# A change to a kernel

A Trainium2 kernel in raw Bass. Each change is traced through the code before it is run; then its result is given, and at the end why.

## The inputs

From the reference program:

~~~python
D_MODEL = 1024
BATCH = 1
SEQ = 256
DEPTH = 2
N_MIXERS = 2
SSM_GROUP = 16
SSM_GROUPS = D_MODEL // SSM_GROUP
SSM_STATE = 64
ATTN_HEADS = 8
ATTN_HD = D_MODEL // ATTN_HEADS // 2
Q_BLOCK = 128
REL_BUCKETS = 32
REL_MAX_EXACT = REL_BUCKETS // 2
REL_MAX_DIST = 128
D_FF = 2816
N_EXPERTS = 8
TOP_K = 2
RMS_EPS = 1e-6
N_SSM_LAYERS = (DEPTH + 1) // 2
N_ATTN_LAYERS = DEPTH // 2
N_DENSE_LAYERS = (DEPTH + 1) // 2
N_MOE_LAYERS = DEPTH // 2
kernel_name = "hybrid_s5_diffattn_moe_trunk"
_drawn_inputs = setup_inputs
def setup_inputs(seed: int = 0) -> dict:
    key = jax.random.key(seed)
    ks = jax.random.split(key, 24)
    nrm = jax.random.normal
    D, G, P, C, F, E = D_MODEL, SSM_GROUPS, SSM_STATE, SSM_GROUP, D_FF, N_EXPERTS
    NA, NB, ND, NM = N_SSM_LAYERS, N_ATTN_LAYERS, N_DENSE_LAYERS, N_MOE_LAYERS
    a_im0 = jnp.pi * jnp.arange(P, dtype=jnp.float32)
    return {
        "x": nrm(ks[0], (BATCH, SEQ, D), jnp.float32),
        "norm_mix_g": 1.0 + 0.01 * nrm(ks[1], (DEPTH, D)),
        "norm_ffn_g": 1.0 + 0.01 * nrm(ks[2], (DEPTH, D)),
        "final_norm_g": 1.0 + 0.01 * nrm(ks[3], (D,)),
        "ssm_a_re": -0.5 + 0.01 * nrm(ks[4], (NA, G, P)),
        "ssm_a_im": a_im0 + 0.01 * nrm(ks[5], (NA, G, P)),
        "ssm_log_dt": jax.random.uniform(ks[6], (NA, G), minval=math.log(1e-3), maxval=math.log(1e-1)),
        "ssm_b_re": nrm(ks[7], (NA, G, P, C)) * (2 * C) ** -0.5,
        "ssm_b_im": nrm(ks[8], (NA, G, P, C)) * (2 * C) ** -0.5,
        "ssm_c_re": nrm(ks[9], (NA, G, C, P)) * (2 * P) ** -0.5,
        "ssm_c_im": nrm(ks[10], (NA, G, C, P)) * (2 * P) ** -0.5,
        "ssm_d": nrm(ks[11], (NA, D)),
        "ssm_w_glu": nrm(ks[12], (NA, D, 2 * D)) * D ** -0.5,
        "attn_w_qkv": nrm(ks[13], (NB, D, 3 * D)) * D ** -0.5,
        "attn_lambda_q1": 0.1 * nrm(ks[14], (NB, ATTN_HD)),
        "attn_lambda_k1": 0.1 * nrm(ks[15], (NB, ATTN_HD)),
        "attn_lambda_q2": 0.1 * nrm(ks[16], (NB, ATTN_HD)),
        "attn_lambda_k2": 0.1 * nrm(ks[17], (NB, ATTN_HD)),
        "attn_subln_g": 1.0 + 0.01 * nrm(ks[18], (NB, 2 * ATTN_HD)),
        "attn_w_o": nrm(ks[19], (NB, D, D)) * D ** -0.5,
        "rel_bias": 0.5 * nrm(ks[20], (REL_BUCKETS, ATTN_HEADS)),
        "ffn_w_gate_up": nrm(ks[21], (ND, D, 2 * F)) * D ** -0.5,
        "ffn_w_down": nrm(ks[22], (ND, F, D)) * F ** -0.5,
        "moe_router": nrm(jax.random.fold_in(ks[23], 0), (NM, D, E)) * D ** -0.5,
        "moe_w_gate_up": nrm(jax.random.fold_in(ks[23], 1), (NM, E, D, 2 * F)) * D ** -0.5,
        "moe_w_down": nrm(jax.random.fold_in(ks[23], 2), (NM, E, F, D)) * F ** -0.5,
    }
def setup_inputs(seed=0):
    import zlib
    import numpy as np
    out = dict(_drawn_inputs(seed))
    spreads = {}
    factors = {'norm_mix_g': 5.277,
     'final_norm_g': 36.128,
     'ssm_a_re': 64.0,
     'attn_lambda_q1': 5.042,
     'attn_subln_g': 27.02,
     'norm_ffn_g': 2.949}
    for name, (base, spread) in spreads.items():
        noise = np.random.default_rng([zlib.crc32(name.encode()), seed]).standard_normal(out[name].shape)
        drawn = base * np.exp(spread * noise) if base else spread * noise
        out[name] = __import__('jax').numpy.asarray(drawn.astype(out[name].dtype))
    for name, factor in factors.items():
        out[name] = (out[name] * factor).astype(out[name].dtype)
    return out
~~~

## The kernel

This version passes the check below. Parts that the changes do not touch are left out, as marked.

~~~python
import math
from contextlib import ExitStack
import concourse.bass as bass
from concourse import mybir
F32 = mybir.dt.float32
F32R = mybir.dt.float32r
I32 = mybir.dt.int32
U32 = mybir.dt.uint32
ALU = mybir.AluOpType
ACT = mybir.ActivationFunctionType
AX = mybir.AxisListType
P = 128
D = 1024
DC = D // P
SEQ = 256
TC = SEQ // P
EPS = 1e-6
BANK = 512
G = 64
C = 16
ST = 64
CH = P // C
NCH = SEQ // CH
# ... lines 24 to 29 stand in the diff
BUCKETS = 32
MAX_EXACT = BUCKETS // 2
MAX_DIST = 128
# ... lines 33 to 43 left out
PART_SLOTS = 6
# ... lines 45 to 49 left out
FIRST_FFN = 2 * GLU_BLOCKS
# ... lines 51 to 72 left out
def trunk(nc, x, norm_mix_g, norm_ffn_g, final_norm_g, ssm_a_re, ssm_a_im, ssm_log_dt, ssm_b_re,
# ... lines 74 to 77 left out
    with ctx:
        def sem(name):
            return ctx.enter_context(nc.semaphore(name))
        def sbuf_in(stack):
            return lambda name, shape, dt=F32: stack.enter_context(nc.sbuf_tensor(name, shape, dt))
        sb = sbuf_in(ctx)
        x_res = sb("x_res", [P, TC, D])
        ident = sb("ident", [P, P])
        ones = sb("ones", [P, P])
        upto = sb("upto", [P, P])
        slot_no = sb("slot_no", [P, P])
        gain_rows = sb("gain_rows", [3 * DC, P])
# ... lines 90 to 96 stand in the diff
        pT = sbuf_in(beside)("pT", [P, 2, 3 * P])
        beside.close()
        final_gain = sbuf_in(beside)("final_gain", [P, D])
        beside.close()
        hT_hi = sb("hT_hi", [P, DC, SEQ], F32R)
        hT_lo = sb("hT_lo", [P, DC, SEQ], F32R)
        raw = [None] * RAW_SLOTS
        EARLY = 2
        for r in range(EARLY):
# ... lines 106 to 139 stand in the diff
            raw[r] = sb(f"raw{r}", [P, TILE])
        hi = [sb(f"hi{k}", [P, PART], F32R) for k in range(PART_SLOTS)]
        lo = [sb(f"lo{k}", [P, PART], F32R) for k in range(PART_SLOTS)]
# ... lines 143 to 180 left out
        def bank(b, n=1):
            return ps[:, b * BANK:(b + n) * BANK]
        SCATTER_BANKS = (4, 5, 1, 3)
        rel_scratch = nc.dram_tensor("rel_scratch", [P, H * RELW], F32, kind="Internal")
        x32_in, xres_in = sem("x32_in"), sem("xres_in")
        prep_in, bc_in, b_in, c_in = sem("prep_in"), sem("bc_in"), sem("b_in"), sem("c_in")
        gain_in, const_in = sem("gain_in"), sem("const_in")
        raw_in = [sem(f"raw_in{r}") for r in range(RAW_SLOTS)]
        hi_ready, lo_wide, lo_down, part_used = (
            sem("hi_ready"), sem("lo_wide"), sem("lo_down"), sem("part_used"))
        pool_const, pool_step = sem("pool_const"), sem("pool_step")
        dve_step, act_step = sem("dve_step"), sem("act_step")
# ... lines 193 to 203 stand in the diff
        ms_ready, rms_ready, o_scaled = sem("ms_ready"), sem("rms_ready"), sem("o_scaled")
        sq_done, xn_ready, hT_ps = sem("sq_done"), sem("xn_ready"), sem("hT_ps")
        hT_gained, hi_sides, lo_sides = sem("hT_gained"), sem("hi_sides"), sem("lo_sides")
        silu_done, act_ready = sem("silu_done"), sem("act_ready")
        actT_ps, actT_hi_ready, actT_lo_ready = sem("actT_ps"), sem("actT_hi_ready"), sem("actT_lo_ready")
        ffn_add = sem("ffn_add")
        qkv_sb = sem("qkv_sb")
        table_in, rel_filled, rel_out, bias_in, lam_ready = (
            sem("table_in"), sem("rel_filled"), sem("rel_out"), sem("bias_in"), sem("lam_ready"))
        sc_ps, sc_sb, max_done, exp_done, probs_ready = (
            sem("sc_ps"), sem("sc_sb"), sem("max_done"), sem("exp_done"), sem("probs_ready"))
        pT_ps, pT_sb, o_ps, osq_done, o_sb = sem("pT_ps"), sem("pT_sb"), sem("o_ps"), sem("osq_done"), sem("o_sb")
        oT_ps, oT_gained, wo_add = sem("oT_ps"), sem("oT_gained"), sem("wo_add")
        router_in, logit_ps, top_diff, top_exp, sel_ready, cnt_ps, routed = (
            sem("router_in"), sem("logit_ps"), sem("top_diff"), sem("top_exp"), sem("sel_ready"),
            sem("cnt_ps"), sem("routed"))
        pick_ready, gate_pick_ready, gather_ps, xe_gained, xeT_hi_ready, xeT_lo_ready = (
            sem("pick_ready"), sem("gate_pick_ready"), sem("gather_ps"), sem("xe_gained"),
            sem("xeT_hi_ready"), sem("xeT_lo_ready"))
        pgT_ps, pgT_sb, ye_sb, scat_ps, scat_add = (
            sem("pgT_ps"), sem("pgT_sb"), sem("ye_sb"), sem("scat_ps"), sem("scat_add"))
        final_ready, out_done = sem("final_ready"), sem("out_done")
        CONSTS = 5
# ... lines 227 to 238 left out
        class Pass:
# ... lines 240 to 242 left out
            def add(self, per_pass, n):
# ... lines 244 to 272 left out
        def split_hi(act_e, at, p):
            r, fills, cols = at.raw(p)
            act_e.wait_ge(raw_in[r], fills * 32)
            if at is not Before or p >= PART_SLOTS:
                act_e.wait_ge(part_used, at.parts(p - PART_SLOTS + 1))
            nc.scalar.activation(hi[at.slot(p)][:, :], raw[r][:, cols], ACT.Copy).then_inc(hi_ready, 1)
# ... lines 279 to 285 left out
        def _(sp):
            sp.dma_start(a_raw[:, 0, :, :], ssm_a_re[0].rearrange("(h i) p -> i h p", h=2)).then_inc(prep_in, 16)
            sp.dma_start(a_raw[:, 1, :, :], ssm_a_im[0].rearrange("(h i) p -> i h p", h=2)).then_inc(prep_in, 16)
# ... lines 289 to 294 stand in the diff
                        "g c p -> (g c) p").rearrange("(k r) p -> r k p", r=P)).then_inc(c_in, 16)
            for r, src in enumerate((ssm_b_re, ssm_b_im)):
# ... lines 297 to 304 stand in the diff
            def tile_dst(r, down_tile, halves):
                if down_tile:
                    return raw[r][:, :].rearrange("p (fc n) -> p fc n", fc=2)
# ... lines 308 to 310 left out
            def load_tile(r, src, down_tile, halves):
                dst = tile_dst(r, down_tile, halves)
                for k in range(2):
                    if down_tile or not halves:
                        part = slice(k * dst.shape[1] // 2, (k + 1) * dst.shape[1] // 2)
                        sp.dma_start(dst[:, part, :], src[:, part, :]).then_inc(raw_in[r], 16)
                    else:
                        sp.dma_start(dst[:, :, k, :], src[:, :, k, :]).then_inc(raw_in[r], 16)
# ... lines 319 to 327 left out
            def load_static(n):
# ... lines 329 to 335 left out
                if n < FIRST_FFN:
                    src = halves_src(glu_w, D, n // 2, n % 2)
                elif n < FIRST_QKV:
                    src, down_tile = mixer_src(gu_w, lambda j: dn_w[j], n - FIRST_FFN)
                else:
                    w, m = (qkv_w, n - FIRST_QKV) if n < FIRST_WO else (wo_w, n - FIRST_WO)
                    src = w[:, 4 * (m % 2):4 * (m % 2) + 4, m // 2 * BANK:(m // 2 + 1) * BANK]
# ... lines 343 to 356 stand in the diff
            sp.dma_start(table[:, :, :], rel_bias.rearrange("b h -> (b h)").unsqueeze(0).to_broadcast(
                [P, BUCKETS * H])).then_inc(table_in, 16)
            for k, src in enumerate((attn_lambda_q1, attn_lambda_k1, attn_lambda_q2, attn_lambda_k2)):
                sp.dma_start(lam_in[:, k, :], src.to_broadcast([P, HD])).then_inc(table_in, 16)
# ... lines 361 to 376 left out
            def load_expert_tile(at, e, t):
# ... lines 378 to 384 left out
                src, down_tile = mixer_src(egu_w[bass.ds(e, 1)].rearrange("o p dc n -> (o p) dc n"),
# ... lines 386 to 408 left out
            sp.dma_start(final_gain[:, :], final_norm_g.unsqueeze(0).to_broadcast([P, D])).then_inc(const_in, 16)
# ... lines 410 to 414 left out
        def _(pool):
            n_step = [0]
            def step(ins):
                n_step[0] += 1
                ins.then_inc(pool_step, 1)
                pool.wait_ge(pool_step, n_step[0])
            step(pool.memset(ident[:, :], 0.0))
            pool.affine_select(out=ident[:, :], in_=ident[:, :], compare_op=ALU.not_equal, fill=1.0,
                               base=0, pattern=[[-1, P]], channel_multiplier=1).then_inc(pool_const, 1)
            step(pool.memset(ones[:, :], 1.0))
            pool.affine_select(out=upto[:, :], in_=ones[:, :], compare_op=ALU.is_ge, fill=0.0,
# ... lines 426 to 464 stand in the diff
            for b in range(BUCKETS):
                lo, hi = SEQ - edges[b + 1], SEQ - edges[b]
                ins = pool.tensor_copy(relrow[:, :, lo:hi], table[:, b, :].unsqueeze(2).to_broadcast([P, H, hi - lo]))
            ins.then_inc(rel_filled, 1)
            for n in range(2 * FIRST_FFN, 2 * FIRST_QKV):
                if Before.is_down(n):
# ... lines 471 to 484 left out
        def _(act_e):
            n_step = [0]
            def step(ins):
                n_step[0] += 1
                ins.then_inc(act_step, 1)
                act_e.wait_ge(act_step, n_step[0])
            def activation(*a, **k):
                return nc.scalar.activation(*a, **k)
            n_root = [0]
            def root(ms):
                n_root[0] += 1
                act_e.wait_ge(ms_ready, n_root[0])
                activation(ms, ms, ACT.Sqrt).then_inc(rms_ready, 1)
            act_e.wait_ge(prep_in, 48)
            activation(dt_[:, :], log_dt[:, :], ACT.Exp).then_inc(act_prep, 1)
            act_e.wait_ge(dve_prep, 1)
            activation(prep[:, 1, :], prep[:, 0, :], ACT.Exp).then_inc(act_prep, 1)
            activation(prep[:, 3, :], prep[:, 2, :], ACT.Sin, scale=0.5).then_inc(act_prep, 1)
            activation(prep[:, 4, :], prep[:, 2, :], ACT.Sin).then_inc(act_prep, 1)
            act_e.wait_ge(x32_in, 16)
            for s in range(CH):
                ins = activation(uT[0:NCH, 0:NCH, :].rearrange("p a b -> p (a b)"), x32[:, s, :], ACT.Square,
                                 accum_out=small[0:NCH, s:s + 1])
# ... lines 508 to 519 stand in the diff
                    activation(bt[:, :, :, :].rearrange("p r i s -> p (r i s)")[:, b * BANK:(b + 1) * BANK],
                               bank(b), ACT.Copy).then_inc(bt_sb, 1)
                act_e.wait_ge(xin_ps, q + 1)
                src = bank(4, 2).rearrange("p (r i v n) -> p r i v n", r=2, i=QP, v=2)
                for h in range(2):
                    part = slice(h * ST, (h + 1) * ST)
# ... lines 526 to 551 stand in the diff
                    if p == 3:
                        act_e.wait_ge(part_used, 4 * n + 4)
                        for c in range(TC):
# ... lines 555 to 558 left out
            def squares(ready, value):
                for c in range(TC):
                    act_e.wait_ge(ready, value(c))
                    activation(xn[:, c, :], x_res[:, c, :], ACT.Square,
                               accum_out=small[:, 8 + c:9 + c]).then_inc(sq_done, 1)
                root(small[:, 8:8 + TC])
            n_hT = [0]
            def round_side(side, ps_banks, ready):
                for k in range(2):
                    act_e.wait_ge(ready[0], ready[1](k))
                    activation(side(k), ps_banks(k), ACT.Copy).then_inc(hi_sides, 1)
# ... lines 570 to 576 left out
            def mixer_pass(at, finish):
                for j in range(J + 1):
# ... lines 579 to 590 left out
                    if j < J:
                        for c in range(at.nb):
                            act_e.wait_ge(actT_ps, at.items(at.nb * j + c + 1))
                            activation(actT_hi[:, c, :], bank(2 + c)[:, 0:2 * P], ACT.Copy).then_inc(actT_hi_ready, 1)
# ... lines 595 to 601 left out
            for n in range(QKV_BLOCKS):
# ... lines 603 to 605 left out
                for m in range(4 if n < 4 else TC):
                    if n < 4:
                        o, src = (qT, kT)[n // 2][:, 4 * (n % 2) + m, :], bank(4 * (n % 2) + m)[:, 0:SEQ]
                    else:
                        o, src = v[:, m, (n - 4) * BANK:(n - 3) * BANK], bank(4 * (n % 2) + m)
# ... lines 611 to 672 left out
            for c in range(TC):
                act_e.wait_ge(scat_add, n_pass * (4 * E))
                activation(xn[:, c, :], x_res[:, c, :], ACT.Square,
                           accum_out=small[:, 8 + c:9 + c]).then_inc(sq_done, 1)
            root(small[:, 8:8 + TC])
        @block.vector
        def _(dve):
            n_step = [0]
            def step(ins):
                n_step[0] += 1
                ins.then_inc(dve_step, 1)
                dve.wait_ge(dve_step, n_step[0])
            tt, ts, stt = dve.tensor_tensor, dve.tensor_scalar, dve.scalar_tensor_tensor
            mul, add, sub = ALU.mult, ALU.add, ALU.subtract
            n_rms = [0]
            def inverse_mean(ms, width):
                step(ts(ms, ms, 1.0 / width, EPS, mul, add))
                dve.reciprocal(ms, ms).then_inc(ms_ready, 1)
                n_rms[0] += 1
                dve.wait_ge(rms_ready, n_rms[0])
            dve.wait_ge(prep_in, 48)
            dve.wait_ge(act_prep, 1)
# ... lines 695 to 711 left out
            tt(w(6), w(6), w(7), add).then_inc(dve_prep, 1)
            dve.wait_ge(dve_prep, 1)
            step(dve.reciprocal(w(6), w(6)))
            dve.wait_ge(act_prep, 4)
# ... lines 716 to 722 left out
            step(tt(w(10), w(10), w(12), add))
            step(tt(w(10), w(10), w(6), mul))
            step(tt(w(11), w(9), arf, mul))
# ... lines 726 to 734 stand in the diff
            for n in (1, 2, 4):
                lo, hi = slice(1, n + 1), slice(n + 1, 2 * n + 1)
                t = tmp_v[:, 0:n * PAIRS].rearrange("p (k i) -> p k i", k=n)
                by = lambda r: pw[:, r, n:n + 1, :].to_broadcast([P, n, PAIRS])
# ... lines 739 to 752 left out
            t = tmp_v[:, 0:PAIRS * C].rearrange("p (i c) -> p i c", i=PAIRS)
            step(tt(bb[:, 0, :, :], b_raw[:, 0, :, :], cf(0), mul))
            step(tt(t, b_raw[:, 1, :, :], cf(1), mul))
            step(tt(bb[:, 0, :, :], bb[:, 0, :, :], t, sub))
            step(tt(bb[:, 1, :, :], b_raw[:, 1, :, :], cf(0), mul))
# ... lines 758 to 789 stand in the diff
                dve.wait_ge(gk_re, q + 1)
            out_powers(0)
            out_powers(1)
            dve.memset(state[:, :, :, 0], 0.0)
            dve.wait_ge(xin_sb, 4 * ROUNDS)
            step(dve.tensor_copy(state[:, :, :, 1], xin[:, :, :, 0]))
            prod = tmp_v[:, 0:4 * PAIRS].rearrange("p (o r i) -> p o r i", o=2, r=2)
            for n in range(1, NCH - 1):
                s_n = state[:, :, :, n].unsqueeze(1).to_broadcast([P, 2, 2, PAIRS])
                step(tt(prod, carry[:, :, :, :], s_n, mul))
                step(tt(prod[:, :, 0, :], prod[:, :, 0, :], prod[:, :, 1, :], add))
                ins = tt(state[:, :, :, n + 1], prod[:, :, 0, :], xin[:, :, :, n], add)
# ... lines 802 to 827 stand in the diff
                split_lo(dve, Before, p)
            dve.wait_ge(xres_in, 16)
            for n in range(GLU_BLOCKS):
                for p in range(4):
                    if p == 3:
                        for c in range(TC):
# ... lines 834 to 836 left out
                            tt(x_res[:, c, n * FH:(n + 1) * FH], x_res[:, c, n * FH:(n + 1) * FH], gate[:, c, :],
                               add).then_inc(glu_add, 1)
# ... lines 839 to 841 left out
            def lo_of_side(o, full, rounded):
                n_side[0] += 1
                dve.wait_ge(hi_sides, n_side[0])
                tt(o, full, rounded.bitcast(F32), sub).then_inc(lo_sides, 1)
            def mixer_pass(at, between):
                for j in range(J + 1):
# ... lines 848 to 859 left out
                    if j < J:
                        for c in range(at.nb):
                            dve.wait_ge(actT_hi_ready, at.items(at.nb * j + c + 1))
                            tt(actT_lo[:, c, :], bank(2 + c)[:, 0:2 * P], actT_hi[:, c, :].bitcast(F32),
                               sub).then_inc(actT_lo_ready, 1)
                        between(j)
            def norm():
                k = n_norm[0]
                dve.wait_ge(sq_done, CH + TC * (k + 1))
                inverse_mean(small[:, 8:8 + TC], D)
                for c in range(TC):
                    ts(xn[:, c, :], x_res[:, c, :], small[:, 8 + c:9 + c], None, mul).then_inc(xn_ready, 1)
# ... lines 872 to 962 left out
            logit, top, first, second, sel, comb = (rt[:, :, k, :] for k in (0, 1, 5, 6, 7, 8))
# ... lines 964 to 993 left out
            def gathered(n):
                for k in range(2):
                    dve.wait_ge(gather_ps, 2 * n + (k - 1))
                    o = bank(6 + k).rearrange("p (dc s) -> p dc s", dc=4)
                    tt(o, o, gain[:, 2, 4 * k:4 * k + 4].unsqueeze(2).to_broadcast([P, 4, P]), mul).then_inc(xe_gained, 1)
                for k in range(2):
                    dve.wait_ge(xeT_hi_ready, 2 * n + (k - 1))
                    tt(xeT_lo[:, 4 * k:4 * k + 4, :], bank(6 + k).rearrange("p (dc s) -> p dc s", dc=4),
                       xeT_hi[:, 4 * k:4 * k + 4, :].bitcast(F32), sub).then_inc(xeT_lo_ready, 1)
            def expert(it):
# ... lines 1004 to 1011 left out
                for u, b in enumerate(SCATTER_BANKS):
# ... lines 1013 to 1015 left out
                    tt(o, o, bank(b), add).then_inc(scat_add, 1)
# ... lines 1017 to 1026 left out
            dve.wait_ge(sq_done, CH + TC * 4)
            inverse_mean(small[:, 8:8 + TC], D)
            for c in range(TC):
                stt(xn[:, c, :], x_res[:, c, :], small[:, 8 + c:9 + c], final_gain[:, :], mul, mul).then_inc(final_ready, 1)
        @block.tensor
        def _(pe):
            mm = pe.matmul
            def transpose(o, i, n=P):
                return pe.transpose(o, i, ident[0:n, 0:n])
            pe.wait_ge(pool_const, CONSTS)
            pe.wait_ge(c_in, 64)
            for r in range(2):
                for k in range(4):
                    ins = transpose(bank(4 + r)[:, k * P:(k + 1) * P], c_raw[:, r, k, :, :].rearrange("p h s -> p (h s)"))
# ... lines 1041 to 1048 stand in the diff
            for g in range(G):
                b, k = divmod(g, C)
                ins = transpose(bank(b)[:, k * NCH:(k + 1) * NCH], h32[:, g, :, :].rearrange("n s c -> n (s c)"), NCH)
                if k == C - 1:
                    ins.then_inc(u_ps, 1)
            for q in range(ROUNDS):
                pe.wait_ge(bp_re, q + 1)
                pe.wait_ge(bp_im, q + 1)
                for b in range(4):
                    if q == 0:
                        pe.wait_ge(u_sb, b + 1)
                    else:
# ... lines 1061 to 1067 stand in the diff
                    pe.wait_ge(act_prep, 6)
                else:
                    pe.wait_ge(xin_sb, 4 * q)
                for r in range(2):
                    for i in range(QP):
                        g = q * QP + i
                        at = (r * QP + i) * 2 * NCH
# ... lines 1075 to 1131 stand in the diff
                else:
                    pe.wait_ge(lo_wide, at.wide(p + 1))
                return hi[at.slot(p)], lo[at.slot(p)]
            def split_mm(o, left, right, first, last):
                mm(o, left[0], right[0], start=first, stop=False)
# ... lines 1137 to 1153 left out
            pe.wait_ge(lo_sides, 2 * ROUNDS)
# ... lines 1155 to 1214 left out
            def score_products(h):
# ... lines 1216 to 1219 left out
                for m in range(2):
                    part = slice(m * HD, (m + 1) * HD)
# ... lines 1222 to 1321 left out
~~~

## The check

Each version is built for the chip and then run in the instruction-level simulator with its race detector on. The run must end, and the outputs must be finite and agree with the reference within bounds. A version can fail by a data race, a semaphore race, a deadlock, NaN or inf, wrong values, a read of memory that it has not written, or a refusal by the build. The simulator fills memory that was never written with NaN and refuses most reads of bytes that still belong to an earlier tile.

## Change 1, to the kernel above

~~~diff
--- before.py
+++ after.py
@@ -24,6 +24,7 @@
 PAIRS = G // 2
 QP = 8
 ROUNDS = PAIRS // QP
+POOL_PAIRS = 5
 KP = CH + 1
 H = 8
 HD = 64
@@ -90,7 +91,7 @@
         gain = sb("gain", [P, 3, DC])
         small = sb("small", [P, 64])
         beside = ExitStack()
-        bc32 = sbuf_in(beside)("bc32", [NCH, 2, D])
+        bp = sbuf_in(beside)("bp", [P, 2, 2, QP, CH, C])
         beside.close()
         sc = sbuf_in(beside)("sc", [P, 2, 2, 3 * P])
         probs = sbuf_in(beside)("probs", [P, 2, 3 * P])
@@ -106,34 +107,45 @@
             raw[r] = sb(f"raw{r}", [P, TILE])
         ssm_stack = ExitStack()
         ss = sbuf_in(ssm_stack)
-        h32 = ss("h32", [NCH, G, CH, C])
         a_raw = ss("a_raw", [PAIRS, 2, 2, ST])
         log_dt = ss("log_dt", [PAIRS, 2])
         dt_ = ss("dt_", [PAIRS, 2])
+        gain_raw = ss("gain_raw", [G, CH, C])
+        gain_u = ss("gain_u", [P, G])
+        skip_raw = ss("skip_raw", [PAIRS, 2, C])
+        skip = ss("skip", [2 * C, PAIRS, C])
+        eye2 = ss("eye2", [2 * C, C])
+        zero = ss("zero", [2 * C, BANK], mybir.dt.bfloat16)
         prep = ss("prep", [PAIRS, 14, P])
         coef4 = ss("coef4", [P, 4, PAIRS])
         b_raw = ss("b_raw", [P, 2, PAIRS, C])
-        c_raw = ss("c_raw", [P, 2, 4, 2, ST])
+        c_stack = ExitStack()
+        c_raw = sbuf_in(c_stack)("c_raw", [P, 2, 4, 2, ST])
+        c_stack.close()
+        c_neg = ss("c_neg", [P, 2, PAIRS, C])
         c_q = ss("c_q", [P, 2, PAIRS, C])
         bb = ss("bb", [P, 2, PAIRS, C])
+        bb_diag = ss("bb_diag", [P, 2, PAIRS, 2, C])
         pw = ss("pw", [P, 2, KP, PAIRS])
         pr = ss("pr", [P, 2, CH, PAIRS])
         carry = ss("carry", [P, 2, 2, PAIRS])
         tmp_v = ss("tmp_v", [P, QP * KP * C])
         tmp_p = ss("tmp_p", [P, QP * KP * C])
         uT = ss("uT", [P, G, NCH])
+        bt_stack = ExitStack()
+        bt = sbuf_in(bt_stack)("bt", [P, 2, QP, P])
+        bt_stack.close()
+        y64 = ss("y64", [2 * NCH, 2, CH, P])
+        toep = ss("toep", [P, 2, 2, QP, P])
+        state_diag = ss("state_diag", [P, 2, PAIRS, 2, NCH])
+        x_stack = ExitStack()
+        x32 = sbuf_in(x_stack)("x32", [NCH, CH, D])
+        h32 = sbuf_in(x_stack)("h32", [NCH, G, CH, C])
+        x_stack.close()
+        gk = ss("gk", [P, ROUNDS, 2, QP, KP, C])
         xin = ss("xin", [P, 2, PAIRS, NCH])
         state = ss("state", [P, 2, PAIRS, NCH])
-        kern = ss("kern", [C, 2 * QP, P])
-        toep = ss("toep", [P, 2, 2 * QP, P])
-        x_stack = ExitStack()
-        x32 = sbuf_in(x_stack)("x32", [NCH, CH, D])
-        x_stack.close()
-        bp = ss("bp", [P, 2, QP, CH, C])
-        bt = ss("bt", [P, 2, QP, P])
-        gk = ss("gk", [P, 2, 2, QP, KP, C])
-        y32 = bp[0:NCH, :, :, :, :].rearrange("n r i s c -> n (r i s c)").rearrange(
-            "n (t h d) -> n t h d", t=CH, h=2)
+        kern = ss("kern", [2 * C, 2, QP, P])
         ssm_stack.close()
         xn = sb("xn", [P, TC, D])
         for r in range(EARLY, RAW_SLOTS):
@@ -193,11 +205,13 @@
         pe_prep, act_prep = sem("pe_prep"), sem("act_prep")
         dve_prep, coef_ready = sem("dve_prep"), sem("coef_ready")
         u_ps, u_sb = sem("u_ps"), sem("u_sb")
-        h_ready, hd_ready = sem("h_ready"), sem("hd_ready")
+        h_ready, zeroed = sem("h_ready"), sem("zeroed")
         bp_re, bp_im, bt_ps, bt_sb = sem("bp_re"), sem("bp_im"), sem("bt_ps"), sem("bt_sb")
         xin_ps, xin_sb = sem("xin_ps"), sem("xin_sb")
         gk_re, gk_im, kern_ps, kern_sb = sem("gk_re"), sem("gk_im"), sem("kern_ps"), sem("kern_sb")
-        toep_in, toep_zero = sem("toep_in"), sem("toep_zero")
+        toep_in = [sem(f"toep_in{k}") for k in range(2)]
+        inside_done = sem("inside_done")
+        bb_diag_ready, state_top, state_bottom = sem("bb_diag_ready"), sem("state_top"), sem("state_bottom")
         state_ready, y_ps, y_sb = sem("state_ready"), sem("y_ps"), sem("y_sb")
         yT_ps, gelu_done = sem("yT_ps"), sem("gelu_done")
         glu_sig, glu_add = sem("glu_sig"), sem("glu_add")
@@ -289,6 +303,9 @@
             sp.dma_start(log_dt[:, :], ssm_log_dt[0].rearrange("(h i) -> i h", h=2),
                          allow_slow_non_contiguous=True).then_inc(prep_in, 16)
             sp.dma_start(x32[:, :, :], x[0].rearrange("(n t) d -> n t d", t=CH)).then_inc(x32_in, 16)
+            sp.dma_start(gain_raw[:, :, :], norm_mix_g[0:1, :].rearrange("o (g c) -> g o c", c=C).to_broadcast(
+                [G, CH, C])).then_inc(bc_in, 16)
+            sp.dma_start(skip_raw[:, :, :], ssm_d[0].rearrange("(h i c) -> i h c", h=2, c=C)).then_inc(bc_in, 16)
             for r, src in enumerate((ssm_c_re, ssm_c_im)):
                 for h in range(2):
                     sp.dma_start(c_raw[:, r, :, h, :], src[0][h * PAIRS:(h + 1) * PAIRS].rearrange(
@@ -297,8 +314,6 @@
                 for h in range(2):
                     sp.dma_start(b_raw[h * ST:(h + 1) * ST, r, :, :],
                                  src[0][h * PAIRS:(h + 1) * PAIRS].rearrange("i p c -> p i c")).then_inc(b_in, 16)
-            for k, src in enumerate((norm_mix_g[0:1, :], ssm_d[0:1, :])):
-                sp.dma_start(bc32[:, k, :], src.to_broadcast([NCH, D])).then_inc(bc_in, 16)
             for k, src in enumerate((norm_ffn_g[0], norm_mix_g[1], norm_ffn_g[1])):
                 sp.dma_start(gain_rows[k * DC:(k + 1) * DC, :], src.rearrange("(c p) -> c p", p=P)).then_inc(gain_in, 16)
             sp.dma_start(x_res[:, :, :], x[0].rearrange("(c p) d -> p c d", p=P)).then_inc(xres_in, 16)
@@ -343,14 +358,15 @@
                 load_tile(n % RAW_SLOTS, src, down_tile, halves)
             for n in range(EARLY):
                 load_static(n)
+            sp.wait_ge(zeroed, 1)
             for q in range(ROUNDS):
-                sp.wait_ge(toep_zero, 1)
-                sp.wait_ge(kern_sb, 4 * (q + 1))
+                sp.wait_ge(kern_sb, 2 * (q + 1))
                 if q >= 2:
-                    sp.wait_ge(y_ps, 4 * (q - 1))
+                    sp.wait_ge(inside_done, q - 1)
                 for s in range(CH):
-                    sp.dma_start(toep[s * C:(s + 1) * C, q % 2, :, s * C:P],
-                                 kern[:, :, 0:P - s * C]).then_inc(toep_in, 16)
+                    for h in range(2):
+                        sp.dma_start(toep[s * C:(s + 1) * C, q % 2, h, :, s * C:P],
+                                     kern[h * C:(h + 1) * C, q % 2, :, 0:P - s * C]).then_inc(toep_in[q % 2], 16)
             sp.wait_ge(yT_ps, 4)
             for n in range(EARLY, FIRST_FFN):
                 load_static(n)
@@ -426,39 +442,34 @@
                                base=0, pattern=[[1, P]], channel_multiplier=-1).then_inc(pool_const, 1)
             pool.iota(slot_no[:, :], [[1, P]], base=0, channel_multiplier=0,
                       allow_small_or_imprecise_dtypes=True).then_inc(pool_const, 3)
-            pool.memset(toep[:, :, :, :], 0.0).then_inc(toep_zero, 1)
-            t = tmp_p[:, 0:QP * CH * C].rearrange("p (i s c) -> p i s c", i=QP, s=CH)
+            pool.memset(bb_diag[:, :, :, :, :], 0.0)
+            pool.memset(zero[:, :], 0.0)
+            pool.memset(state_diag[:, :, :, :, :], 0.0)
+            pool.memset(toep[:, :, :, :, :], 0.0).then_inc(zeroed, 1)
             pool.wait_ge(dve_prep, 2)
-            pool.wait_ge(h_ready, 1)
-            for q in range(ROUNDS):
-                if q >= 1:
-                    pool.wait_ge(bt_ps, 4 * q)
-                i = slice(q * QP, (q + 1) * QP)
-                b_of = lambda r: bb[:, r, i, :].unsqueeze(2).to_broadcast([P, QP, CH, C])
-                p_of = lambda r: pr[:, r, :, i].rearrange("p s i -> p i s").unsqueeze(3).to_broadcast([P, QP, CH, C])
-                step(pool.tensor_tensor(bp[:, 1, :, :, :], b_of(0), p_of(1), ALU.mult))
-                step(pool.tensor_tensor(t, b_of(1), p_of(0), ALU.mult))
-                pool.tensor_tensor(bp[:, 1, :, :, :], bp[:, 1, :, :, :], t, ALU.add).then_inc(bp_im, 1)
-            def skip():
-                pool.wait_ge(u_sb, 4)
-                for s in range(CH):
-                    ins = pool.tensor_tensor(h32[:, :, s, :], h32[:, :, s, :],
-                                             bc32[:, 1, :].rearrange("n (g c) -> n g c", g=G), ALU.mult)
-                ins.then_inc(hd_ready, 1)
-            t9 = tmp_p[:, :].rearrange("p (i k c) -> p i k c", i=QP, k=KP)
+            t = tmp_p[:, 0:POOL_PAIRS * CH * C].rearrange("p (i s c) -> p i s c", i=POOL_PAIRS, s=CH)
             for q in range(ROUNDS):
                 if q >= 2:
-                    pool.wait_ge(y_ps, 4 * (q - 1))
+                    pool.wait_ge(bt_ps, 4 * (q - 1))
+                i = slice(q * QP, q * QP + POOL_PAIRS)
+                b_of = lambda r: bb[:, r, i, :].unsqueeze(2).to_broadcast([P, POOL_PAIRS, CH, C])
+                p_of = lambda r: pr[:, r, :, i].rearrange("p s i -> p i s").unsqueeze(3).to_broadcast(
+                    [P, POOL_PAIRS, CH, C])
+                o = bp[:, q % 2, 1, 0:POOL_PAIRS, :, :]
+                step(pool.tensor_tensor(o, b_of(0), p_of(1), ALU.mult))
+                step(pool.tensor_tensor(t, b_of(1), p_of(0), ALU.mult))
+                pool.tensor_tensor(o, o, t, ALU.add).then_inc(bp_im, 1)
+            t9 = tmp_p[:, :].rearrange("p (i k c) -> p i k c", i=QP, k=KP)
+            pool.wait_ge(act_prep, 6)
+            pool.wait_ge(u_ps, 4)
+            for q in range(ROUNDS):
                 i = slice(q * QP, (q + 1) * QP)
-                c_of = lambda r: c_q[:, r, i, :].unsqueeze(2).to_broadcast([P, QP, KP, C])
+                c_of = lambda r: c_neg[:, r, i, :].unsqueeze(2).to_broadcast([P, QP, KP, C])
                 p_of = lambda r: pw[:, r, :, i].rearrange("p k i -> p i k").unsqueeze(3).to_broadcast([P, QP, KP, C])
-                g = gk[:, q % 2, 1, :, :, :]
+                g = gk[:, q, 1, :, :, :]
                 step(pool.tensor_tensor(g, c_of(0), p_of(1), ALU.mult))
                 step(pool.tensor_tensor(t9, c_of(1), p_of(0), ALU.mult))
-                step(pool.tensor_tensor(g, g, t9, ALU.add))
-                pool.tensor_scalar(g, g, -1.0, None, ALU.mult).then_inc(gk_im, 1)
-                if q == 1:
-                    skip()
+                pool.tensor_tensor(g, g, t9, ALU.add).then_inc(gk_im, 1)
             pool.wait_ge(table_in, 16 * 6)
             edges = bucket_edges()
             step(pool.memset(relrow[:, :, :], NEG))
@@ -508,12 +519,22 @@
                 ins.then_inc(sq_done, 1)
                 act_e.wait_ge(sq_done, s + 1)
             root(small[0:NCH, 0:CH])
+            act_e.wait_ge(rms_ready, 1)
+            for s in range(CH):
+                ins = activation(h32[:, :, s, :], x32[:, s, :].rearrange("n (g c) -> n g c", g=G), ACT.Copy,
+                                 scale=small[0:NCH, s:s + 1])
+            ins.then_inc(h_ready, 1)
             act_e.wait_ge(pe_prep, 1)
             for r in range(2):
-                activation(c_q[:, r, :, :].rearrange("p i c -> p (i c)"), bank(4 + r), ACT.Copy).then_inc(act_prep, 1)
-            for b in range(4):
-                act_e.wait_ge(u_ps, b + 1)
-                activation(uT[:, b * C:(b + 1) * C, :].rearrange("p g n -> p (g n)"), bank(b), ACT.Copy).then_inc(u_sb, 1)
+                o = lambda z: z[:, r, :, :].rearrange("p i c -> p (i c)")
+                activation(o(c_neg), bank(4 + r), ACT.Copy, scale=-1.0)
+                activation(o(c_q), bank(4 + r), ACT.Copy).then_inc(act_prep, 1)
+            act_e.wait_ge(dve_prep, 2)
+            act_e.wait_ge(zeroed, 1)
+            for h in range(2):
+                part = slice(h * ST, (h + 1) * ST)
+                activation(bb_diag[part, :, :, h, :].rearrange("p r i c -> p (r i) c"),
+                           bb[part, :, :, :].rearrange("p r i c -> p (r i) c"), ACT.Copy).then_inc(bb_diag_ready, 1)
             for q in range(ROUNDS):
                 for b in range(4):
                     act_e.wait_ge(bt_ps, 4 * q + b + 1)
@@ -526,26 +547,31 @@
                     for r in range(2):
                         activation(xin[part, r, q * QP:(q + 1) * QP, :], src[part, r, :, h, :],
                                    ACT.Copy).then_inc(xin_sb, 1)
+            def responses(q):
+                if q >= 2:
+                    act_e.wait_ge(toep_in[q % 2], 16 * 2 * CH * (q // 2))
+                for b in range(2):
+                    act_e.wait_ge(kern_ps, 2 * q + b + 1)
+                    activation(kern[:, q % 2, 4 * b:4 * b + 4, :].rearrange("p i k -> p (i k)"),
+                               bank(4 + b)[0:2 * C, :], ACT.Copy).then_inc(kern_sb, 1)
+            responses(0)
+            responses(1)
+            act_e.wait_ge(state_ready, 1)
             for q in range(ROUNDS):
-                if q >= 1:
-                    act_e.wait_ge(toep_in, 16 * CH * q)
-                for b in range(4):
-                    act_e.wait_ge(kern_ps, 4 * q + b + 1)
-                    activation(kern[:, 4 * b:4 * b + 4, :].rearrange("p g k -> p (g k)"), bank(4 + b % 2)[0:C, :],
-                               ACT.Copy).then_inc(kern_sb, 1)
-            for p in range(2):
-                split_hi(act_e, Before, p)
+                activation(state_diag[0:ST, :, q * QP:(q + 1) * QP, 0, :], state[0:ST, :, q * QP:(q + 1) * QP, :],
+                           ACT.Copy).then_inc(state_top, 1)
             for b in range(4):
+                if b + 2 < ROUNDS:
+                    responses(b + 2)
                 act_e.wait_ge(yT_ps, b + 1)
-                act_e.wait_ge(hd_ready, 1)
                 out_t = bank(6 + b % 2)
                 activation(out_t, out_t, ACT.Gelu_apprx_tanh).then_inc(gelu_done, 1)
                 act_e.wait_ge(gelu_done, b + 1)
                 for k in range(2):
                     activation(hT_hi[:, b + 4 * k, :].rearrange("p (n t) -> p t n", t=CH),
-                               out_t[:, k * SEQ:(k + 1) * SEQ].rearrange("p (t n) -> p t n", t=CH),
+                               out_t.rearrange("p (t h n) -> p h t n", t=CH, h=2)[:, k],
                                ACT.Copy).then_inc(hi_sides, 1)
-            for p in range(2, PART_SLOTS):
+            for p in range(PART_SLOTS):
                 split_hi(act_e, Before, p)
             for n in range(GLU_BLOCKS):
                 for p in range(4):
@@ -726,9 +752,16 @@
             step(tt(w(12), w(7), aif, mul))
             step(tt(w(11), w(11), w(12), sub))
             tt(w(11), w(11), w(6), mul).then_inc(coef_ready, 1)
+            dve.wait_ge(sq_done, CH)
+            inverse_mean(small[0:NCH, 0:CH], D)
             dve.wait_ge(pe_prep, 3)
             step(dve.tensor_copy(gain[:, :, :].rearrange("p k c -> p (k c)"), bank(7)[:, 0:3 * DC]))
             step(dve.tensor_copy(coef4[:, :, :].rearrange("p k i -> p (k i)"), bank(6)[:, 0:4 * PAIRS]))
+            dve.tensor_copy(gain_u[:, :], bank(6)[:, P:P + G])
+            dve.wait_ge(pool_const, CONSTS)
+            step(tt(eye2[:, :], ident[0:2 * C, 0:C], ident[0:2 * C, C:2 * C], add))
+            tt(skip[:, :, :], eye2[:, :].unsqueeze(1).to_broadcast([2 * C, PAIRS, C]),
+               bank(6)[0:2 * C, P + G:P + G + PAIRS].unsqueeze(2).to_broadcast([2 * C, PAIRS, C]), mul)
             dve.memset(pw[:, 0, 0, :], 1.0)
             dve.memset(pw[:, 1, 0, :], 0.0)
             step(dve.tensor_copy(pw[:, :, 1, :], coef4[:, 0:2, :]))
@@ -758,32 +791,37 @@
             step(tt(t, b_raw[:, 0, :, :], cf(1), mul))
             tt(bb[:, 1, :, :], bb[:, 1, :, :], t, add).then_inc(dve_prep, 1)
             dve.wait_ge(dve_prep, 2)
-            dve.wait_ge(sq_done, CH)
-            dve.wait_ge(bc_in, 32)
-            inverse_mean(small[0:NCH, 0:CH], D)
-            for s in range(CH):
-                ins = stt(h32[:, :, s, :], x32[:, s, :].rearrange("n (g c) -> n g c", g=G), small[0:NCH, s:s + 1],
-                          bc32[:, 0, :].rearrange("n (g c) -> n g c", g=G), mul, mul)
-            ins.then_inc(h_ready, 1)
-            dve.wait_ge(h_ready, 1)
-            t = tmp_v[:, 0:QP * CH * C].rearrange("p (i s c) -> p i s c", i=QP, s=CH)
-            for q in range(ROUNDS):
-                if q >= 1:
-                    dve.wait_ge(bt_ps, 4 * q)
-                i = slice(q * QP, (q + 1) * QP)
-                b_of = lambda r: bb[:, r, i, :].unsqueeze(2).to_broadcast([P, QP, CH, C])
-                p_of = lambda r: pr[:, r, :, i].rearrange("p s i -> p i s").unsqueeze(3).to_broadcast([P, QP, CH, C])
-                step(tt(bp[:, 0, :, :, :], b_of(0), p_of(0), mul))
-                step(tt(t, b_of(1), p_of(1), mul))
-                tt(bp[:, 0, :, :, :], bp[:, 0, :, :, :], t, sub).then_inc(bp_re, 1)
+            def in_powers(q):
+                if q >= 2:
+                    dve.wait_ge(bt_ps, 4 * (q - 1))
+                for r, first, op in ((1, POOL_PAIRS, add), (0, 0, sub)):
+                    n = QP - first
+                    t = tmp_v[:, 0:n * CH * C].rearrange("p (i s c) -> p i s c", i=n, s=CH)
+                    i = slice(q * QP + first, (q + 1) * QP)
+                    b_of = lambda z: bb[:, z, i, :].unsqueeze(2).to_broadcast([P, n, CH, C])
+                    p_of = lambda z: pr[:, z, :, i].rearrange("p s i -> p i s").unsqueeze(3).to_broadcast([P, n, CH, C])
+                    o = bp[:, q % 2, r, first:QP, :, :]
+                    step(tt(o, b_of(0), p_of(r), mul))
+                    step(tt(t, b_of(1), p_of(1 - r), mul))
+                    ins = tt(o, o, t, op)
+                    if r == 1:
+                        step(ins)
+                ins.then_inc(bp_re, 1)
                 dve.wait_ge(bp_re, q + 1)
+            in_powers(0)
+            for b in range(4):
+                dve.wait_ge(u_ps, b + 1)
+                tt(uT[:, b * C:(b + 1) * C, :], bank(b).rearrange("p (g n) -> p g n", g=C),
+                   gain_u[:, b * C:(b + 1) * C].unsqueeze(2).to_broadcast([P, C, NCH]), mul).then_inc(u_sb, 1)
+            for q in range(1, ROUNDS):
+                in_powers(q)
             dve.wait_ge(act_prep, 6)
             def out_powers(q):
                 t9 = tmp_v[:, :].rearrange("p (i k c) -> p i k c", i=QP, k=KP)
                 i = slice(q * QP, (q + 1) * QP)
                 c_of = lambda r: c_q[:, r, i, :].unsqueeze(2).to_broadcast([P, QP, KP, C])
                 p_of = lambda r: pw[:, r, :, i].rearrange("p k i -> p i k").unsqueeze(3).to_broadcast([P, QP, KP, C])
-                g = gk[:, q % 2, 0, :, :, :]
+                g = gk[:, q, 0, :, :, :]
                 step(tt(g, c_of(0), p_of(0), mul))
                 step(tt(t9, c_of(1), p_of(1), mul))
                 tt(g, g, t9, sub).then_inc(gk_re, 1)
@@ -802,26 +840,29 @@
                 if n < NCH - 2:
                     step(ins)
             ins.then_inc(state_ready, 1)
+            dve.wait_ge(state_ready, 1)
+            dve.wait_ge(zeroed, 1)
             def lo_of_output(q):
                 dve.wait_ge(hi_sides, 2 * (q + 1))
                 for k in range(2):
                     o = lambda z: z[:, q + 4 * k, :].rearrange("p (n t) -> p t n", t=CH)
-                    tt(o(hT_lo), bank(6 + q % 2)[:, k * SEQ:(k + 1) * SEQ].rearrange("p (t n) -> p t n", t=CH),
+                    tt(o(hT_lo), bank(6 + q % 2).rearrange("p (t h n) -> p h t n", t=CH, h=2)[:, k],
                        o(hT_hi).bitcast(F32), sub).then_inc(lo_sides, 1)
-            dve.wait_ge(hd_ready, 1)
             for q in range(ROUNDS):
-                for b in range(4):
-                    half, k = divmod(b, 2)
-                    g = half * PAIRS + q * QP + 4 * k
-                    dve.wait_ge(y_ps, 4 * q + b + 1)
-                    if q >= 1:
-                        dve.wait_ge(yT_ps, q)
-                    tt(y32[:, :, half, 4 * k * C:4 * (k + 1) * C].rearrange("n t (g c) -> n g t c", g=4),
-                       h32[:, g:g + 4, :, :], bank(b)[0:NCH, :].rearrange("n (g t c) -> n g t c", g=4, t=CH),
-                       add).then_inc(y_sb, 1)
-                if q + 2 < ROUNDS:
-                    out_powers(q + 2)
-                if q >= 1:
+                dve.tensor_copy(state_diag[ST:P, :, q * QP:(q + 1) * QP, 1, :],
+                                state[ST:P, :, q * QP:(q + 1) * QP, :]).then_inc(state_bottom, 1)
+            out_powers(2)
+            for q in range(ROUNDS):
+                if q >= 2:
+                    dve.wait_ge(yT_ps, q - 1)
+                for b in range(2):
+                    dve.wait_ge(y_ps, 2 * q + b + 1)
+                    dve.tensor_copy(y64[:, q % 2, :, 4 * b * C:4 * (b + 1) * C].rearrange("n t (i c) -> n i t c", i=4),
+                                    bank(2 * (q % 2) + b)[0:2 * NCH, :].rearrange("n (i t c) -> n i t c", i=4, t=CH)
+                                    ).then_inc(y_sb, 1)
+                if q == 0:
+                    out_powers(3)
+                else:
                     lo_of_output(q - 1)
             lo_of_output(ROUNDS - 1)
             for p in range(PART_SLOTS):
@@ -1041,8 +1082,11 @@
             ins.then_inc(pe_prep, 1)
             pe.wait_ge(coef_ready, 1)
             for k in range(4):
-                ins = transpose(bank(6)[:, k * PAIRS:(k + 1) * PAIRS], prep[:, 8 + k, :], PAIRS)
-            ins.then_inc(pe_prep, 1)
+                transpose(bank(6)[:, k * PAIRS:(k + 1) * PAIRS], prep[:, 8 + k, :], PAIRS)
+            pe.wait_ge(bc_in, 32)
+            transpose(bank(6)[:, P:P + G], gain_raw[:, :, :].rearrange("g s c -> g (s c)"), G)
+            transpose(bank(6)[0:2 * C, P + G:P + G + PAIRS], skip_raw[:, :, :].rearrange("i h c -> i (h c)"),
+                      PAIRS).then_inc(pe_prep, 1)
             pe.wait_ge(gain_in, 48)
             transpose(bank(7)[:, 0:3 * DC], gain_rows[:, :], 3 * DC).then_inc(pe_prep, 1)
             pe.wait_ge(h_ready, 1)
@@ -1061,7 +1105,7 @@
                         pe.wait_ge(bt_sb, 4 * (q - 1) + b + 1)
                     for k in range(4):
                         r, i = divmod(4 * b + k, QP)
-                        ins = transpose(bank(b)[:, k * P:(k + 1) * P], bp[:, r, i, :, :].rearrange("p s c -> p (s c)"))
+                        ins = transpose(bank(b)[:, k * P:(k + 1) * P], bp[:, q % 2, r, i, :, :].rearrange("p s c -> p (s c)"))
                     ins.then_inc(bt_ps, 1)
                 pe.wait_ge(bt_sb, 4 * (q + 1))
                 if q == 0:
@@ -1075,57 +1119,66 @@
                         ins = mm(bank(4, 2)[:, at:at + 2 * NCH], bt[:, r, i, :], uT[:, g::PAIRS, :],
                                  start=True, stop=True)
                 ins.then_inc(xin_ps, 1)
-            def groups(q):
-                for b in range(4):
-                    half, k = divmod(b, 2)
-                    yield b, [(half, 4 * k + n) for n in range(4)]
             def impulse(q):
                 pe.wait_ge(gk_re, q + 1)
                 pe.wait_ge(gk_im, q + 1)
                 if q == 0:
+                    pe.wait_ge(bb_diag_ready, 2)
                     pe.wait_ge(xin_sb, 4 * ROUNDS)
-                for b, members in groups(q):
-                    if 4 * q + b >= 2:
-                        pe.wait_ge(kern_sb, 4 * q + b - 1)
-                    for n, (half, i) in enumerate(members):
-                        part = slice(half * ST, (half + 1) * ST)
+                for b in range(2):
+                    if q >= 1:
+                        pe.wait_ge(kern_sb, 2 * (q - 1) + b + 1)
+                    o = bank(4 + b)[0:2 * C, :]
+                    for n in range(4):
+                        i = 4 * b + n
                         for r in range(2):
-                            ins = mm(bank(4 + b % 2)[0:C, n * P:(n + 1) * P], bb[part, r, q * QP + i, :],
-                                     gk[part, q % 2, r, i, 0:CH, :], start=(r == 0), stop=(r == 1))
-                    ins.then_inc(kern_ps, 1)
-            def mixer_out(q):
-                pe.wait_ge(toep_in, 16 * CH * (q + 1))
-                for b, members in groups(q):
-                    if q >= 1:
-                        pe.wait_ge(y_sb, 4 * (q - 1) + b + 1)
-                    for n, (half, i) in enumerate(members):
-                        part = slice(half * ST, (half + 1) * ST)
-                        o = bank(b)[0:NCH, n * P:(n + 1) * P]
-                        mm(o, uT[:, half * PAIRS + q * QP + i, :], toep[:, q % 2, 4 * b + n, :],
-                           start=True, stop=False)
+                            mm(o[:, n * P:(n + 1) * P], bb_diag[:, r, q * QP + i, :, :].rearrange("p h c -> p (h c)"),
+                               gk[:, q, r, i, 0:CH, :], start=(n == 0 and r == 0), stop=False)
+                    at = q * QP + 4 * b
+                    mm(o.rearrange("m (n k) -> m n k", n=4)[:, :, 0:C], ident[0:2 * C, 0:2 * C],
+                       skip[:, at:at + 4, :], start=False, stop=True).then_inc(kern_ps, 1)
+            def inside(q):
+                pe.wait_ge(toep_in[q % 2], 16 * 2 * CH * (q // 2 + 1))
+                if q >= 2:
+                    pe.wait_ge(y_sb, 2 * (q - 1))
+                for b in range(2):
+                    mm(bank(2 * (q % 2) + b)[0:2 * NCH, :], zero[:, 0:2 * NCH], zero[:, :], start=True, stop=False)
+                    for n in range(4):
+                        for h in range(2):
+                            i = 4 * b + n
+                            ins = mm(bank(2 * (q % 2) + b)[h * NCH:(h + 1) * NCH, n * P:(n + 1) * P],
+                                     uT[:, h * PAIRS + q * QP + i, :], toep[:, q % 2, h, i, :],
+                                     start=False, stop=False)
+                ins.then_inc(inside_done, 1)
+            def carried(q):
+                pe.wait_ge(state_top, q + 1)
+                pe.wait_ge(state_bottom, q + 1)
+                for b in range(2):
+                    for n in range(4):
+                        i = 4 * b + n
                         for r in range(2):
-                            ins = mm(o, state[part, r, q * QP + i, :], gk[part, q % 2, r, i, 1:KP, :],
-                                     start=False, stop=(r == 1))
+                            ins = mm(bank(2 * (q % 2) + b)[0:2 * NCH, n * P:(n + 1) * P],
+                                     state_diag[:, r, q * QP + i, :, :].rearrange("p h n -> p (h n)"),
+                                     gk[:, q, r, i, 1:KP, :], start=False, stop=(n == 3 and r == 1))
                     ins.then_inc(y_ps, 1)
             def mixer_out_T(q):
-                pe.wait_ge(y_sb, 4 * (q + 1))
+                pe.wait_ge(y_sb, 2 * (q + 1))
                 if q >= 2:
                     pe.wait_ge(lo_sides, 2 * (q - 1))
-                for half in range(2):
-                    for s in range(CH):
-                        ins = transpose(bank(6 + q % 2)[:, half * SEQ + s * NCH:half * SEQ + (s + 1) * NCH],
-                                        y32[:, s, half, :], NCH)
+                for s in range(CH):
+                    ins = transpose(bank(6 + q % 2)[:, s * 2 * NCH:(s + 1) * 2 * NCH], y64[:, q % 2, s, :], 2 * NCH)
                 ins.then_inc(yT_ps, 1)
             impulse(0)
             impulse(1)
-            pe.wait_ge(state_ready, 1)
-            mixer_out(0)
-            for q in range(1, ROUNDS):
-                if q + 1 < ROUNDS:
-                    impulse(q + 1)
-                mixer_out_T(q - 1)
-                mixer_out(q)
-            mixer_out_T(ROUNDS - 1)
+            inside(0)
+            inside(1)
+            for q in range(ROUNDS):
+                carried(q)
+                if q + 2 < ROUNDS:
+                    impulse(q + 2)
+                mixer_out_T(q)
+                if q + 2 < ROUNDS:
+                    inside(q + 2)
             def part_ready(at, p):
                 if at.is_down(p):
                     pe.wait_ge(lo_down, at.down(p + 1))
~~~

### Trace

1. Hunks in order.
 - POOL_PAIRS=5.
 - `bc32` gives way to `bp` [P,2,2,8,8,16] in `beside`.
 - The SSM stack is laid out again: `c_raw` under `c_neg`, `bt` under `y64`, `x32`+`h32` under `gk`/`xin`/`state`/`kern`; new `skip`, `eye2`, `zero`, `bb_diag`, `state_diag`.
 - Semaphores: `zeroed`, two `toep_in`, `inside_done`, `bb_diag_ready`, `state_top`, `state_bottom`.
 - SP: gain and skip loads, toep DMAs per half.
 - Pool: memsets, 5 of 8 imaginary pairs, `gk_im` from `c_neg`.
 - ACT: writes `h32`, `c_neg`, `bb_diag`, `kern`, the top of `state_diag`; all split_hi calls come later.
 - DVE: norm earlier, `skip`, `in_powers`, `uT`, the bottom of `state_diag`, `y64`.
 - PE: bank 6 gains two transposes; impulse (banks 4,5), inside and carried (banks 0-3), output transposes (6,7).

2. Space. New SSM bytes per partition: small pieces 1024+16+512+256+128+2048+64+1024=5072; prep 7168; coef4 512; b_raw, c_neg, c_q, bb 16384; bb_diag 8192; pw, pr, carry 4864; tmp 9216; uT 8192; bt/y64 8192; toep and state_diag 32768; x32+h32 65536 (the later set is 36864+3*8192=61440). Sum 166096. Before it: x_res 8192, four constants 2048, gain_rows 512, gain 96, small 256, hT pair 16384, two raw tiles 16384 (TILE=2048 from `fc=2` by D), so 43872. Total 209968 against about 208 KiB. About 3 KB remains, enough for small alignment pads.

3. Are overlaid bytes dead? `c_neg` (4096 B) covers `c_raw`; ACT writes it after `pe_prep` 1, attached after the last c transpose. `y64` (8192 B) covers `bt`; the first copy waits `y_ps`, behind every `bt` matmul on PE. `gk` covers x32 and the first 4096 B of h32. ACT finishes x32 before `h_ready`; PE reads h32 before `u_ps` 4; Pool waits `u_ps` 4 and DVE waited it for `uT`. `xin`, `state`, `kern` lie in the rest of h32 and come later. `bp` (16384 B) covers hT_hi+hT_lo, first written after `yT_ps` 1. All closed.

4. Norm start. DVE waits `sq_done` 8 after coef_ready; ACT's squares need only prep, dve_prep 1 and x32. `ms_ready` 1, root, `rms_ready` 1, then ACT waits `rms_ready` before using `small` as scale. No cycle. The junk written to `uT` by the squares precedes `h_ready`, hence `u_ps`, hence DVE's `uT` writes. A per-partition scale operand on ACTIVATE is allowed by the Trainium skill (ScalarE: Activation LUTs).

5. Bank 6. Columns 0:128, 128:192 and 192:224 are disjoint; `bc_in` 32 matches two DMAs. DVE reads after `pe_prep` 3. `gain_u[(s c), g]` matches uT's partitions. `eye2` needs ident: `wait_ge(pool_const, CONSTS)`, 1+1+3=5. `step` separates eye2 from `skip`. `skip[(h c), i, c']` is d on c=c'. Each DVE instruction has at most one PSUM tensor. Values agree.

6. in_powers. q=0: DVE writes imaginary pairs 5:8, then real 0:8; Pool writes imaginary 0:5. PE waits both semaphores. q=2 reuses slot 0 behind `bt_ps` 4, set by round 0; q=3 behind 8. tmp_v reuse between passes is covered by `if r == 1: step(ins)`. DVE evacuates `u_ps` before round 1, and PE round 0 needs `u_sb`, so round 2's wait resolves.

7. Zeroes. Only the last memset carries `zeroed`; could an earlier one be unfinished? Each Q7 core starts the next instruction after its own share, and completion needs all eight, so the last covers the earlier ones. ACT waits `zeroed` before `bb_diag`, DVE before the bottom of state_diag, SP before toep. PE reaches `zero` and toep through toep_in.

8. Impulse. K=128, M=32, rows (h c) because bb_diag is block diagonal. Does one start per bank suffice for four column blocks? The Trainium skill (PSUM) says first_mm clears the bank's bits on written quadrants; blocks n=1..3, r=0 then overwrite and r=1 adds. The identity matmul writes [32,4,16] at stride 128, adding skip to lag 0. The missing `stop` elsewhere has no observable effect on hardware by that page. `gk_im` is c_neg products, so the sign equals the removed multiply by -1.

9. kern and toep. q=0 and 1 fill two slots. responses(2) waits toep_in[0] 256 = 16*16; SP's q=2 transfers wait `kern_sb` 6, behind that wait, so no foreign increment meets 256. inside(0) also waits 256, and q=2 DMAs wait `inside_done` 1. q=2 needs 512, q=3 likewise on index 1. Shapes: source 16 x 8 x (128-16s), destination the same.

10. inside. The zero matmul M=64 sets bits on both quadrants over 512 columns with data 0; u matmuls land at partitions 0 and 32 (legal column starts), then carried adds [64,128] blocks, row h*32+n on both sides. state_diag off-blocks are zero. Banks 0-3 previously held bt; PE already waited `bt_sb` 16. Banks 4,5 are freed by `xin_sb` 16. inside(2) waits `y_sb` 2 for banks 0,1; inside(3) waits 4 for banks 2,3.

11. Is there a cycle in the tail? PE: carried0, impulse2, T0, inside2, carried1, impulse3, T1, inside3, carried2, T2, carried3, T3. impulse2 needs gk_re 3 (out_powers(2), before DVE's loop) and kern_sb 4. T0 needs y_sb 2 from carried0. impulse3 needs gk_re 4, in DVE's q=0 after y_sb 2, and kern_sb 6 from responses(2), issued before ACT's yT_ps 1 wait. T1 needs y_sb 4, before lo_of_output(0). responses(3) needs kern_ps 8 and toep_in[1] 256, met before T1 completes. T2 needs lo_sides 2; T3 needs y_sb 8 and lo_sides 4, from lo_of_output(1) in DVE's q=2. DVE's q=3 needs yT_ps 2. All advance.

12. Outputs. y64 slot reuse: q=2 waits yT_ps 1, q=3 waits 2. Transpose s writes columns s*64 as (t h n); ACT and DVE both read `"p (t h n) -> p h t n"` at k, into chunk b+4k, channel h*512+q*128+(i c). Bank 6/7 reuse waits lo_sides.

13. Later tiles. raw loads wait `yT_ps` 4; all split_hi now follow ACT's yT_ps 4 wait, and split_lo follows the DVE tail. Every SSM reader is behind those. The tiles in the lines left out cannot be checked.

14. Nothing found fails. The riskiest new accesses are gk over x32/h32, closed by `pool.wait_ge(u_ps, 4)`, and the single start per bank, closed by the zero-region rule. Remaining doubt lies in the narrow SBUF margin. The forecast is a pass.

Verdict before the run: it passes the check (chance of passing: 82 in 100).

### Result

The version passed the check.

## Why change 1 passed

A near version failed with a semaphore race:

~~~text
SemaphoreRace: PE (I-5509) waits for semaphore $145 toep_in >= 256, which can be met by SP (I-76) (incremented it to 16), SP (I-77) (incremented it to 32), SP (I-78) (incremented it to 48), SP (I-79) (incremented it to 64), SP (I-80) (incremented it to 80), SP (I-81) (incremented it to 96), SP (I-82) (incremented it to 112), SP (I-83) (incremented it to 128), SP (I-84) (incremented it to 144), SP (I-85) (incremented it to 160), SP (I-86) (incremented it to 176), SP (I-87) (incremented it to 192), SP (I-88) (incremented it to 208), SP (I-89) (incremented it to 224), SP (I-90) (incremented it to 240), SP (I-91) (incremented it to 256) and also by SP (I-79) (incremented it to 64), SP (I-80) (in [cut]
~~~

From that version to this one (the hunks that bear on the fault; 6 others are left out):

~~~diff
--- before.py
+++ after.py
@@ -209,5 +210,6 @@
         xin_ps, xin_sb = sem("xin_ps"), sem("xin_sb")
         gk_re, gk_im, kern_ps, kern_sb = sem("gk_re"), sem("gk_im"), sem("kern_ps"), sem("kern_sb")
-        toep_in, inside_done = sem("toep_in"), sem("inside_done")
+        toep_in = [sem(f"toep_in{k}") for k in range(2)]
+        inside_done = sem("inside_done")
         bb_diag_ready, state_top, state_bottom = sem("bb_diag_ready"), sem("state_top"), sem("state_bottom")
         state_ready, y_ps, y_sb = sem("state_ready"), sem("y_ps"), sem("y_sb")
@@ -365,5 +367,5 @@
                     for h in range(2):
                         sp.dma_start(toep[s * C:(s + 1) * C, q % 2, h, :, s * C:P],
-                                     kern[h * C:(h + 1) * C, q % 2, :, 0:P - s * C]).then_inc(toep_in, 16)
+                                     kern[h * C:(h + 1) * C, q % 2, :, 0:P - s * C]).then_inc(toep_in[q % 2], 16)
             sp.wait_ge(yT_ps, 4)
             for n in range(EARLY, FIRST_FFN):
@@ -547,5 +550,5 @@
             def responses(q):
                 if q >= 2:
-                    act_e.wait_ge(toep_in, 16 * 2 * CH * (q - 1))
+                    act_e.wait_ge(toep_in[q % 2], 16 * 2 * CH * (q // 2))
                 for b in range(2):
                     act_e.wait_ge(kern_ps, 2 * q + b + 1)
@@ -1138,8 +1139,9 @@
                        skip[:, at:at + 4, :], start=False, stop=True).then_inc(kern_ps, 1)
             def inside(q):
-                pe.wait_ge(toep_in, 16 * 2 * CH * (q + 1))
+                pe.wait_ge(toep_in[q % 2], 16 * 2 * CH * (q // 2 + 1))
                 if q >= 2:
                     pe.wait_ge(y_sb, 2 * (q - 1))
                 for b in range(2):
+                    mm(bank(2 * (q % 2) + b)[0:2 * NCH, :], zero[:, 0:2 * NCH], zero[:, :], start=True, stop=False)
                     for n in range(4):
                         for h in range(2):
~~~

The easiest place to break was the handshake on the two `toep` slots. In the near version every transfer raised one `toep_in`. The message names the fault: PE waits for `toep_in >= 256`, which SP I-76 to I-91 can meet, and so can another set beginning with I-79. The other set is cut off, but likely mixes in round 1. Round 1's sixteen transfers need only `kern_sb` 4, which `responses(0)` and `responses(1)` supply without any wait on `toep_in`. Both rounds can therefore be in flight, and round 1's increments can stand in for unfinished ones of round 0.

The rule comes from the message. The DMA page agrees: two in-flight DMAs sharing a semaphore can satisfy a wait before the first has landed.

Now `toep_in[q % 2]` separates the rounds. Index 0 gets 8 * 2 * 16 = 256 from round 0, and more only from round 2. Round 2's transfers wait for `kern_sb` 6, which ACT raises only after `act_e.wait_ge(toep_in[q % 2], 16 * 2 * CH * (q // 2))` has seen 256. They also wait for `inside_done` 1, after PE's own wait. Index 1 works the same way for rounds 1 and 3, where `inside` waits for 256 and 512. Each threshold thus needs all increments issued so far on its index.

The trace in hindsight. The forecast was right. Step 9 decided it: it gave the two indices their counts, 256 then 512, and showed round 2 held behind `kern_sb` 6 and `inside_done` 1. Step 14 ranked the `gk` overlay and the single start per bank as riskier; the near run failed on the semaphore instead. Step 2's total of 209968 bytes rests on a `TILE` of 2048 inferred from `fc=2`; the accepted build settles that the space fits, not that figure. Step 13 left the later tiles open because their lines are not printed; the pass settles them for the checker. The bank clearing of step 8 also passed in the simulator; on a chip it is not run.

To carry over. When DMA rounds are double buffered, check whether the next round can be issued before the current round's increments have all landed; if it can, and a wait counts only the current round's increments, either hold the next round behind that count or give the two rounds separate semaphores, each reused only behind its earlier increments or behind the wait that counts them.
